# A change to a kernel

A Trainium2 kernel in raw Bass. Each change is traced through the code before it is run; then its result is given, and at the end why.

## The inputs

From the reference program:

~~~python
D_MODEL = 1024
BATCH = 1
SEQ = 512
DEPTH = 1
ROPE_THETA = 500000.0
NORM_EPS = 1e-6
BLOCK_Q = 128
MLA_HEADS = 8
MLA_NOPE_DIM = 64
MLA_ROPE_DIM = 32
MLA_QK_DIM = MLA_NOPE_DIM + MLA_ROPE_DIM
MLA_V_DIM = 64
MLA_Q_RANK = 384
MLA_KV_RANK = 256
MLA_WIDTH = MLA_HEADS * MLA_V_DIM
DIFF_HEADS = 4
DIFF_HEAD_DIM = 64
DIFF_V_DIM = 2 * DIFF_HEAD_DIM
DIFF_ROT_DIM = DIFF_HEAD_DIM // 4
DIFF_QK_WIDTH = DIFF_HEADS * 2 * DIFF_HEAD_DIM
DIFF_WIDTH = DIFF_HEADS * DIFF_V_DIM
N_BRANCHES = 2
IN_SIZES = (MLA_Q_RANK, MLA_KV_RANK, MLA_ROPE_DIM, DIFF_QK_WIDTH, DIFF_QK_WIDTH, DIFF_WIDTH, N_BRANCHES * D_MODEL)
IN_WIDTH = MLA_Q_RANK + MLA_KV_RANK + MLA_ROPE_DIM + 2 * DIFF_QK_WIDTH + DIFF_WIDTH + N_BRANCHES * D_MODEL
FFN_HIDDEN = ((-(-8 * D_MODEL // 3) + 255) // 256) * 256
CHUNK = 64
EPS = 1e-6
ATT_HEADS = 16
ATT_KV_HEADS = 2
HEAD_DIM = 64
ATT_GROUP = ATT_HEADS // ATT_KV_HEADS
ATT_WIDTH = ATT_HEADS * HEAD_DIM
KV_WIDTH = ATT_KV_HEADS * HEAD_DIM
def setup_inputs(seed=0):
    out = dict(first_inputs(seed))
    for name, value in second_inputs(seed + 1).items():
        if name != "x":
            out[name + "_2"] = value
    return out
def setup_inputs(seed=0):
    import zlib
    import numpy as np
    out = dict(_drawn_inputs(seed))
    spreads = {}
    factors = {'norm_mix_g': 3.063,
     'b_gate': 3.195,
     'mla_q_norm_g': 8.0,
     'mla_kv_norm_g': 8.0,
     'diff_lambda_k1': 8.0,
     'diff_lambda_q2': 8.0,
     'diff_subln_g': 6.647,
     'norm_ffn_g': 3.972,
     'norm_final_g': 2.842,
     'norm_g_2': 3.021,
     'b_merge_2': 24.562,
     'att_sinks_2': 64.0,
     'sg_b_2': 2.905,
     'sg_ln_g_2': 8.0,
     'sg_ln_b_2': 29.666}
    for name, (base, spread) in spreads.items():
        noise = np.random.default_rng([zlib.crc32(name.encode()), seed]).standard_normal(out[name].shape)
        drawn = base * np.exp(spread * noise) if base else spread * noise
        out[name] = __import__('jax').numpy.asarray(drawn.astype(out[name].dtype))
    for name, factor in factors.items():
        out[name] = (out[name] * factor).astype(out[name].dtype)
    return out
~~~

## The kernel

This version passes the check below. Parts that the changes do not touch are left out, as marked.

~~~python
import math
from contextlib import ExitStack
import concourse.bass as bass
from concourse import mybir
ALU = mybir.AluOpType
ACT = mybir.ActivationFunctionType
AX = mybir.AxisListType
F32 = mybir.dt.float32
F32R = mybir.dt.float32r
I32 = mybir.dt.int32
P = 128
S = 512
TT = S // P
D = 1024
KD = D // P
# ... lines 16 to 35 left out
COUNTS = [("lat", 4), ("dv", 2), ("qn", 2), ("qp", 1), ("kn", 2), ("mv", 1), ("dk", 2), ("dq", 2),
# ... lines 37 to 39 left out
          ("sgo", 4), ("wo", 7)]
# ... lines 41 to 55 left out
SUM_SLOT = {"out": {"P6": 0, "P7": 1, "P4": 0}, "prod0": {"P6": 0, "P5": 1, "P7": 2, "P4": 0}, "wo": {"P6": 0, "P7": 1, "P4": 0}}
SUM_SLOT["prod1"] = SUM_SLOT["prod0"]
SUM_LOADS = {"out": 0, "prod0": 6, "prod1": 14, "wo": 22}
SUM_WHOLE = {"out": {"P7": 4, "P6": 5, "P4": 6}, "prod0": {"P7": 6, "P5": 6, "P6": 7, "P4": 8}, "wo": {"P7": 4, "P6": 5, "P4": 6}}
SUM_WHOLE["prod1"] = SUM_WHOLE["prod0"]
GROUPED = ("out", "prod0", "prod1", "wo")
ORDER = {n: ("P1", "P2", "P6", "P7", "P5", "P4", "P3") if n == "out" else PRODUCTS for n in GROUPED}
PRODUCT = {U0[n] + i: (n, p) for n in GROUPED for i, p in enumerate(ORDER[n])}
SUMMED_AT = {n: 4 * i for i, n in enumerate(GROUPED)}
SUM_HI_AT = {"out": 0, "prod0": 4, "prod1": 16, "wo": 28}
# ... lines 66 to 76 left out
AT_AT = H_AT + KF - PLAIN0
SG_AT = AT_AT + KD
Y_AT = SG_AT + KD
# ... lines 80 to 137 left out
def mla_tiles(p):
    h, ts = p // 3, MLA_TILES[p % 3]
    at = [P * sum(t + 1 for t in ts[:i]) for i in range(len(ts))]
    return [(4 * h + t, t, slice(a, a + P * (t + 1))) for t, a in zip(ts, at)]
# ... lines 142 to 159 left out
def build(nc, A):
    with ExitStack() as ctx:
# ... lines 162 to 185 left out
        tmp = keep("tmp", [P, 2, S])
# ... lines 187 to 213 left out
        with ExitStack() as b2:
# ... lines 215 to 223 left out
            gu = b2keep("gu", [P, KD, S])
# ... lines 225 to 256 left out
        def row_scratch(i):
            return (tmp if i < 3 else last_sum)[:, :, :]
# ... lines 259 to 317 left out
        merged, chunk_hi_made, chunk_lo_made, silu_made, h_made = sems(
            "merged chunk_hi_made chunk_lo_made silu_made h_made")
        x_gained, down_squared, x3_made = sems("x_gained down_squared x3_made")
        (sum_landed, half_made, p1_kept, product_kept, s_summed, op_hi_made, op_made) = sems(
            "sum_landed half_made p1_kept product_kept s_summed op_hi_made op_made")
# ... lines 323 to 331 left out
        t1_landed, sm_summed = sems("t1_landed sm_summed")
        (y_sum, fin_squared, pre_made, fin_rooted, fin_made, fin_made_act) = sems(
            "y_sum fin_squared pre_made fin_rooted fin_made fin_made_act")
# ... lines 335 to 345 left out
        def quarter(n, half, side):
            m, k0 = {"out": (wout, 0), "wo": (wo2, 0)}.get(n) or (w_down, 8 * int(n[-1]))
            return m[:, k0 + half:k0 + 8:2, 512 * side:512 * side + 512]
        def raw_sum(u):
            n, p = PRODUCT[u]
            if p == "P5" and n in ("out", "wo"):
                return stage[:, u % 2, :] if n == "out" else t1_y[:, :]
            return {"out": osum, "wo": tsum}.get(n, sums)[:, SUM_SLOT[n][p], :]
# ... lines 354 to 411 left out
        def _(sp):
# ... lines 413 to 487 left out
            for u in range(U0["q2"], U0["wo"]):
# ... lines 489 to 502 left out
            u = U0["wo"]
# ... lines 504 to 525 left out
        def _(pool):
# ... lines 527 to 530 left out
            pool.memset(tmp[:, 0, 0:P], 0.0).then_inc(pool_chain, 1)
            pool.memset(tmp[:, 1, :], 0.0).then_inc(pool_chain, 1)
            pool.memset(halfpi, math.pi / 2).then_inc(pool_chain, 1)
            pool.wait_ge(pool_chain, 4)
            pool.affine_select(out=tmp[:, 0, 0:P], in_=tmp[:, 0, 0:P], compare_op=ALU.is_ge, fill=NEG, base=0,
                               pattern=[[-1, P]], channel_multiplier=1).then_inc(consts_made, 1)
            wv = tmp[:, 1, :].rearrange("p (e n) -> p e n", e=2)
# ... lines 538 to 543 left out
            G = nc.gpsimd
            linked = [4]
            def linked_after(ins):
                linked[0] += 1
                ins.then_inc(pool_chain, 1)
                pool.wait_ge(pool_chain, linked[0])
            pool.wait_ge(sincos_made, 2)
            pool.wait_ge(xr_spread, 1)
            pool.wait_ge(lat_scaled, 2 * TT)
            for i in range(2):
                linked_after(G.tensor_tensor(rope_d[:, i, :], rope_d[:, i, :], xr_b[:, :], ALU.mult))
            for n in range(2 * DH):
                dst = dk[:, n, :] if n < DH else dq[:, n % 2, :]
                t = tmp[:, n % 2, :]
                pool.wait_ge(d_swapped, n + 1)
                linked_after(G.tensor_tensor(dst, dst, rope_d[:, 0, :], ALU.mult))
                linked_after(G.tensor_tensor(t, t, rope_d[:, 1, :], ALU.mult))
                G.tensor_tensor(dst, dst, t, ALU.add).then_inc(d_roped, 1)
            v, y, t = diff_var, diff_rstd, diff_nt
            for hd in range(DH):
                pool.wait_ge(o_squared, TT * (hd + 1))
                linked_after(G.tensor_scalar(v, diff_ssq, 1.0 / DV, EPS, ALU.mult, ALU.add))
                if hd:
                    pool.wait_ge(o_scaled, TT * hd)
                linked_after(G.tensor_scalar(y.bitcast(I32), v.bitcast(I32), -0.5, float(0x5f3759df),
                                             ALU.mult, ALU.add))
                for step in range(3):
                    linked_after(G.tensor_tensor(t, y, y, ALU.mult))
                    linked_after(G.tensor_tensor(t, t, v, ALU.mult))
                    linked_after(G.tensor_scalar(t, t, -0.5, 1.5, ALU.mult, ALU.add))
                    if step < 2:
                        linked_after(G.tensor_tensor(y, y, t, ALU.mult))
                    else:
                        G.tensor_tensor(y, y, t, ALU.mult).then_inc(diff_rstd_made, 1)
                        pool.wait_ge(diff_rstd_made, hd + 1)
            def block_into(out, signal, n, half, side, add=False):
                out = out.rearrange("p (k n) -> p k n", k=4)
                (pool.dma_start(out, quarter(n, half, side), accum_op=ALU.add) if add else
                 pool.dma_start(out, quarter(n, half, side))).then_inc(signal, 16)
            u = U0["out"]
            pool.wait_ge(diff_pv_done, 4 * DH)
            for i in range(2):
                block_into(osum[:, i, :], sum_landed, "out", 0, 1)
            pool.wait_ge(sum_landed, 16 * 2)
            for i in range(2):
                block_into(osum[:, i, :], sum_landed, "out", 1, 1, add=True)
            pool.wait_ge(sum_landed, 16 * 4)
            block_into(osum[:, 0, :], sum_landed, "out", 0, 0, add=True)
            pool.wait_ge(w_landed[u % 2], landed_count(u + 4))
            block_into(stage[:, u % 2, :], t1_landed, "out", 0, 1, add=True)
            pool.wait_ge(w_lo_made, unit_of("out", "P6") + 1)
            pool.wait_ge(sum_landed, 16 * 5)
            block_into(osum[:, 0, :], sum_landed, "out", 1, 0, add=True)
            for g in range(GROUPS):
                n = f"prod{g}"
                pool.wait_ge(w_lo_made, ffn_unit(1) + 1 if g == 0 else unit_of("prod0", "P4") + 1)
                block_into(sums[:, 2, :], sum_landed, n, 0, 1)
                block_into(sums[:, 0, :], sum_landed, n, 0, 1)
                block_into(sums[:, 1, :], sum_landed, n, 0, 0)
                pool.wait_ge(sum_landed, 16 * (SUM_LOADS[n] + 3))
                block_into(sums[:, 2, :], sum_landed, n, 1, 1, add=True)
                block_into(sums[:, 0, :], sum_landed, n, 1, 1, add=True)
                block_into(sums[:, 1, :], sum_landed, n, 0, 1, add=True)
                pool.wait_ge(sum_landed, 16 * (SUM_LOADS[n] + 6))
                block_into(sums[:, 0, :], sum_landed, n, 0, 0, add=True)
                pool.wait_ge(w_lo_made, unit_of(n, "P6") + 1)
                pool.wait_ge(sum_landed, 16 * (SUM_LOADS[n] + 7))
                block_into(sums[:, 0, :], sum_landed, n, 1, 0, add=True)
            pool.wait_ge(consts_landed, 80)
            for p in range(WIN_STEPS + 2):
                if p < WIN_PIECES:
                    h, c = window_head(p % 8, 0), 2 * (p % 4)
                    j = 16 * (p // 8 % 2) + h
                    pool.wait_ge(win_max_made, p + 1)
                    G.tensor_tensor(dsink[:, c:c + 2], sinkb[:, h:h + 3:2], nm2[:, j:j + 3:2], ALU.add
                                    ).then_inc(sink_diff, 1)
                if 1 <= p <= WIN_PIECES:
                    q = p - 1
                    j0, c = 0 if q // 8 else P, 2 * (q % 4)
                    pool.wait_ge(rden_made, q + 1)
                    G.tensor_scalar(prob2[:, q % 4, 256 + j0:512], prob2[:, q % 4, 256 + j0:512], rden2[:, c + 1:c + 2],
                                    None, ALU.mult).then_inc(win_p_ready, 1)
                for u, m in WIN_STREAM.banks.get(p - 1, ()):
                    n = 2 * (u - U0["zs"]) + m
# ... lines 628 to 633 stand in the diff
                block_into(tsum[:, i, :], sum_landed, n, 0, 1)
# ... lines 635 to 646 stand in the diff
        @block.scalar
        def _(act):
            act.dma_start(rows[0:ROWS[0][1], :], row_source(ROWS[0][0])).then_inc(first_row_landed, 16)
            act.wait_ge(ident_made, 1)
            nc.scalar.activation(fin_root[:, 5:6], ident[:, 0:1], ACT.Copy)
            def hi(u):
                s = u % 2
                src, k, w = unit_source(u)
                raw = stage[:, s, 0:k * w]
                if u in PRODUCT and src is None:
                    n, p = PRODUCT[u]
                    raw = raw_sum(u)
                    if p == "P5" and n in ("out", "wo"):
                        act.wait_ge(t1_landed, 16 if n == "out" else 48)
                    else:
                        act.wait_ge(sum_landed, 16 * (SUM_LOADS[n] + SUM_WHOLE[n][p]))
                else:
                    act.wait_ge(w_landed[s], landed_count(u))
                if u >= 2:
                    act.wait_ge(w_used, u - 1)
                nc.scalar.activation(w_hi[:, s, 0:k * w], raw, ACT.Copy).then_inc(w_hi_made, 1)
            def bank(u, b):
                g, m = group_of(u) + b // 2, b % 2
                by, count = FULL[g, m]
                if by == "first":
                    act.wait_ge(first_bank_full, count)
                else:
                    act.wait_ge(w_used, count)
                return ps_mm[:, 2 * pair_of(g) + m, :]
            def hi_half(u, h):
                s = u % 2
                src, k, w = unit_source(u)
                act.wait_ge(w_landed[s], landed_count(u))
                if u >= 2:
                    act.wait_ge(w_used, u - 1)
                n = k * w // 2
                ins = nc.scalar.activation(w_hi[:, s, h * n:(h + 1) * n], stage[:, s, h * n:(h + 1) * n], ACT.Copy)
                if h:
                    ins.then_inc(w_hi_made, 1)
            def squares(src, out, acc, signal):
                nc.scalar.activation(out, src, ACT.Square, accum_out=acc).then_inc(signal, 1)
            def norm_hi_chunk(row, base, k):
                act.wait_ge(norm_turned, base + k + 1)
                nc.scalar.activation(act_hi[:, k, :], side_bank(k), ACT.Copy, scale=gain(row, k)).then_inc(norm_hi, 1)
            def norm_hi_chunks(row, base):
                for k in range(KD):
                    norm_hi_chunk(row, base, k)
            def gate_bank(u, m, c):
                g = (gates, gates_b)[c // 8][:, c % 8, :]
                act.wait_ge(bank_free, freed(u, m))
                nc.scalar.activation(g, g, ACT.Tanh, scale=0.5,
                                     bias=hcol[:, ROW0["b_gate"] + c:ROW0["b_gate"] + c + 1]).then_inc(gates_made, 1)
            def diff_bank(u, m):
                n = 2 * (u - U0["dk"]) + m
                if n < DH:
                    nc.scalar.activation(dk[:, n, :], bank(u, m), ACT.Copy).then_inc(bank_free_act, 1)
                else:
                    if n >= DH + 2:
                        act.wait_ge(qd_lo_made, 2 * (n - DH - 1))
                    nc.scalar.activation(dq[:, n % 2, :], bank(u, m), ACT.Copy, scale=DD ** -0.5
                                         ).then_inc(bank_free_act, 1)
            def diff_q_hi(hd):
                act.wait_ge(d_roped, DH + hd + 1)
                for e in range(2):
                    rr = slice(e * DD, e * DD + DD)
                    nc.scalar.activation(qd[rr, 2 * hd + e, :], dq[rr, hd % 2, :], ACT.Copy).then_inc(qd_hi_made, 1)
            def diff_k_hi(hd):
                act.wait_ge(d_roped, hd + 1)
                act.wait_ge(s_full, 6 * hd + 6)
                nc.scalar.activation(kd_hi[:, 2 * hd, :], dk[:, hd, :], ACT.Copy).then_inc(kd_hi_made, 1)
            def part_squares(i, t, kind, src, out, signal):
                c = 8 * kind + 4 * i + t
                squares(src[:, t, 512 * i:512 * i + 512], out, part[:, c:c + 1], signal)
            def first_pair(m, signal):
                nc.scalar.activation(act_hi[:, 0, 2 * m * P:2 * (m + 1) * P].rearrange("p (t n) -> p t n", t=2),
                                     ps_mm[:, 2 * m:2 * m + 2, 0:P], ACT.Copy, scale=col[:, 0:1]).then_inc(signal, 1)
            def first_chunk(k):
                cc = slice(QR * k, QR * k + QR)
                act.wait_ge(first_landed[k], 16)
                nc.scalar.activation(w_hi[:, 0, cc], stage[:, 0, cc], ACT.Copy
# ... lines 727 to 741 left out
            for t in range(TT):
# ... lines 743 to 746 left out
                squares(x_in[:, t, :], tmp[:, :, :].rearrange("p a n -> p (a n)"), ssq[:, 12 + t:13 + t], norm_squared)
# ... lines 748 to 755 left out
            def latent_squares(n, t, a, b):
# ... lines 757 to 759 left out
                squares(lat[:, t, a:b], tmp[:, 0, 0:b - a], ssq[:, 4 * (n // 4) + t:4 * (n // 4) + t + 1], lat_squared)
# ... lines 761 to 798 left out
            for p in range(MLA_STEPS + 3):
                if p > LAG and (p - LAG - 1) % 3 == 2 and p - LAG - 1 < NP:
                    h = (p - LAG - 1) // 3
                    rr = slice((h % 2) * MV, (h % 2) * MV + MV)
# ... lines 803 to 919 left out
            def ffn_squares(n, t):
# ... lines 921 to 925 left out
                part_squares(n, t, 0, res, tmp[:, t % 2, :], norm_squared)
# ... lines 927 to 945 left out
            for j in range(KF // 2):
# ... lines 947 to 962 left out
                if j < 4 * GROUPS:
# ... lines 964 to 968 left out
                    act.wait_ge(s_summed, j + 1)
# ... lines 970 to 975 left out
            def down_squares(n, t):
                for kind in range(2):
# ... lines 978 to 986 left out
                    squares(src, tmp[:, kind, :], part[:, c:c + 1], down_squared)
# ... lines 988 to 1002 left out
            for i in range(4):
                if i:
                    hi(uq2 + i + 2)
                for m in range(2):
                    n = 2 * i + m
                    act.wait_ge(q2_roped, n + 1)
                    for e in range(2):
                        rr = slice(e * AD, e * AD + AD)
                        nc.scalar.activation(q_split[rr, 2 * n + e, :], prob2[rr, m, :], ACT.Copy
                                             ).then_inc(q2_hi_made, 1)
            def z_bank(u, m):
# ... lines 1014 to 1017 left out
                nc.scalar.activation(tmp[:, m, :], gu[:, n, :], ACT.Tanh, scale=0.5
# ... lines 1019 to 1071 left out
            for i in range(4):
                u = U0["u2"] + i
                hi(u + 1)
                for m in range(2):
                    c = 2 * i + m
                    act.wait_ge(bank_free, freed(u, m))
                    nc.scalar.activation(tmp[:, m, :], tmp[:, m, :], ACT.Gelu).then_inc(gelu_made, 1)
# ... lines 1079 to 1089 left out
            for t in range(TT):
                nc.scalar.activation(tmp[:, :, :].rearrange("p a n -> p (a n)"), vs[:, t, :], ACT.Square,
# ... lines 1092 to 1106 left out
            for g in range(8):
# ... lines 1108 to 1111 left out
                nc.scalar.activation(at_hi[:, g, :], tmp[:, g % 2, :], ACT.Copy).then_inc(chunk_hi_made, 1)
                sig_bank(u, m, gu, g, ROW0["b_merge_2"] + 8 + g)
            def sums_hi(i):
                act.wait_ge(s_summed, SUMMED_AT["wo"] - 4 + i + 1)
                nc.scalar.activation(sy_hi[:, i, :, :].rearrange("p a n -> p (a n)"),
                                     tmp[:, :, :].rearrange("p a n -> p (a n)"), ACT.Copy).then_inc(op_hi_made, 1)
            for i in range(4):
# ... lines 1119 to 1122 left out
                for m in range(2):
                    c = 2 * i + m
                    if c == KD - 1:
                        hi(U0["wo"] + 1)
                    act.wait_ge(y_sum, c + 1)
                    nc.scalar.activation(act_hi[:, c, :], gu[:, c, :], ACT.Copy).then_inc(chunk_hi_made, 1)
            sums_hi(3)
            def fin_squares(i, t):
                pos = FIN_SQUARES.index((i, t))
                p = ("P2", "P4")[t // 2] if i == 0 else ("P3", "P5")[t // 2]
                act.wait_ge(product_kept, kept_at("wo", p) + t % 2 + 1)
                part_squares(i, t, 0, res, tmp[:, t % 2, :], fin_squared)
                act.wait_ge(fin_squared, pos + 1)
            nc.scalar.activation(fin_root[:, 4:5], halfpi, ACT.Sqrt)
            u = U0["wo"]
            keep_first("wo", 0, p1_y)
            hi(u + 2)
            keep_first("wo", 1, p1_y)
# ... lines 1141 to 1171 left out
        def _(dve):
            V = nc.vector
            chain = [0]
            def link(ins):
                chain[0] += 1
                ins.then_inc(dve_chain, 1)
                return chain[0]
            def after(n):
                dve.wait_ge(dve_chain, n)
# ... lines 1181 to 1239 left out
            def first_pair(m, signal):
                cc = slice(2 * m * P, 2 * (m + 1) * P)
# ... lines 1242 to 1245 left out
            def first_chunk(k):
                cc = slice(QR * k, QR * k + QR)
# ... lines 1248 to 1259 left out
            V.tensor_copy(causal_r[:, :], tmp[:, 0, 0:P]).then_inc(masks_made, 1)
            V.tensor_copy(window_r[:, :, :], tmp[:, 1, :].rearrange("p (e n) -> p e n", e=2)).then_inc(masks_made, 1)
# ... lines 1262 to 1331 left out
            rr = slice(MN, MQ)
            src = side_bank(5)[MN:MQ, :]
            t = tmp[rr, 1, :]
            after(link(V.stream_shuffle(t, src, swap16)))
            after(link(V.tensor_tensor(t, t, rope_m[rr, 1, :], ALU.mult)))
            after(link(V.tensor_tensor(tmp[rr, 0, :], src, rope_m[rr, 0, :], ALU.mult)))
            after(link(V.tensor_tensor(tmp[rr, 0, :], tmp[rr, 0, :], t, ALU.add)))
            for h in range(MH):
                V.tensor_copy(km[MN:MQ, h, :], tmp[rr, 0, :]).then_inc(kpe_spread, 1)
# ... lines 1341 to 1345 left out
            def rope_bank(u, m, dst, tab, swap, scale=1.0, signal=None, count=None):
                src = bank(u, m)
                t = tmp[:, m, :]
# ... lines 1349 to 1387 left out
            def diff_q_lo(hd):
                for e in range(2):
                    rr, other = slice(e * DD, e * DD + DD), slice((1 - e) * DD, (1 - e) * DD + DD)
# ... lines 1391 to 1398 left out
            for p in range(MLA_STEPS + 3):
# ... lines 1400 to 1415 left out
                if p > LAG and (p - LAG - 1) % 3 == 2 and p - LAG - 1 < NP:
                    h = (p - LAG - 1) // 3
                    rr = slice((h % 2) * MV, (h % 2) * MV + MV)
# ... lines 1419 to 1424 left out
                for u, m in MLA_STREAM.banks.get(p, ()):
# ... lines 1426 to 1429 left out
                    V.stream_shuffle(tmp[:, n % 2, :], dk[:, n, :] if n < DH else dq[:, n % 2, :], swap8
# ... lines 1431 to 1506 left out
            def merge_lo(c):
                dve.wait_ge(chunk_hi_made, MERGED_AT + c + 1)
                V.scalar_tensor_tensor(out=mg_lo[:, c, :], in0=gates[:, c, :], scalar=0.5,
                                       in1=mg_hi[:, c, :].bitcast(F32), op0=ALU.mult, op1=ALU.subtract
                                       ).then_inc(chunk_lo_made, 1)
            def merged_sums(i):
                even, odd, a, b, out = gates[:, 2 * i, :], gates[:, 2 * i + 1, :], slice(0, 2 * P), slice(2 * P, S), row_scratch(i)
                dve.wait_ge(merged, 2 * i + 2)
                if 0 < i < 3:
                    dve.wait_ge(op_made, i)
                if i == 3:
                    dve.wait_ge(w_used, U0["out"])
                link(V.tensor_tensor(out[:, 1, a], even[:, a], even[:, b], ALU.subtract))
                after(link(V.tensor_tensor(out[:, 0, a], even[:, b], odd[:, b], ALU.subtract)))
                after(link(V.tensor_tensor(out[:, 0, b], out[:, 0, a], even[:, a], ALU.subtract)))
                V.tensor_tensor(out[:, 1, b], odd[:, a], out[:, 0, b], ALU.add).then_inc(sm_summed, 1)
            def merged_sums_lo(i):
                dve.wait_ge(op_hi_made, i + 1)
                dve.wait_ge(chunk_lo_made, MERGED_AT + 2 * i + 2)
                V.scalar_tensor_tensor(out=sm_lo[:, i, :, :].rearrange("p a n -> p (a n)"),
                                       in0=row_scratch(i).rearrange("p a n -> p (a n)"), scalar=0.5,
                                       in1=sm_hi[:, i, :, :].bitcast(F32).rearrange("p a n -> p (a n)"),
                                       op0=ALU.mult, op1=ALU.subtract).then_inc(op_made, 1)
# ... lines 1530 to 1566 left out
            right, left, up, down = slice(512, D), slice(0, 512), slice(0, 2), slice(2, 4)
# ... lines 1568 to 1611 left out
            def spread_p1():
                dve.wait_ge(p1_kept, 2 * GROUPS + 2)
                dve.wait_ge(product_kept, 12 * GROUPS + 12)
                right, left = slice(512, D), slice(0, 512)
                for tt, cc, op in ((slice(0, 2), right, ALU.subtract), (slice(2, 4), right, ALU.subtract),
                                   (slice(2, 4), left, ALU.add)):
                    link(V.tensor_tensor(res[:, tt, cc], res[:, tt, cc], xacc[:, :, :], op))
                after(chain[0])
            def operands(j):
# ... lines 1621 to 1625 left out
                V.tensor_tensor(ssum[:, 3, :], sl[:, 1, 0:2 * P], ssum[:, 1, :], ALU.add).then_inc(s_summed, 1)
# ... lines 1627 to 1632 left out
                dve.wait_ge(s_summed, j + 1)
                V.tensor_tensor(s_lo[:, pr, S1:S4 + 1, :], ssum[:, :, :], s_hi[:, pr, S1:S4 + 1, :].bitcast(F32),
                                ALU.subtract).then_inc(op_made, 1)
            for j in range(KF // 2):
                ug, g = ffn_unit(2 * j), group_behind(j)
                uu = ffn_unit(2 * j + 1)
                if 0 < j <= 4 * GROUPS:
                    dve.wait_ge(op_made, SUMMED_AT["prod0"] + j)
# ... lines 1641 to 1647 left out
                for m in range(2):
                    V.tensor_tensor(tmp[:, m, :], bank(uu, m), xr_b[:, :], ALU.mult).then_inc(bank_free, 1)
                    dve.wait_ge(bank_free, freed(uu, m))
                    dve.wait_ge(silu_made, 2 * j + m + 1)
                    V.tensor_tensor(sl[:, m, :], sl[:, m, :], tmp[:, m, :], ALU.mult).then_inc(h_made, 1)
                    if j >= 4 * GROUPS:
                        c = 2 * j + m - PLAIN0
                        dve.wait_ge(chunk_hi_made, H_AT + c + 1)
                        V.tensor_tensor(h_lo[:, c, :], sl[:, m, :], h_hi[:, c, :].bitcast(F32), ALU.subtract
                                        ).then_inc(chunk_lo_made, 1)
# ... lines 1658 to 1672 left out
            def down_gains(n, tokens=slice(0, TT)):
                for t in range(TT)[tokens]:
                    gain_row(n, t, slice(512 * n, 512 * n + 512))
# ... lines 1676 to 1682 left out
            down_rows(0, slice(0, TT))
# ... lines 1684 to 1687 left out
            down_rows(1, slice(0, 2))
            down_gains(0)
            down_rows(1, slice(2, 3))
            down_gains(1, slice(0, 2))
            down_rows(1, slice(3, 4))
            down_gains(1, slice(2, 4))
# ... lines 1694 to 1710 left out
            def q_rests(n):
                for e in range(2):
                    rr, other = slice(e * AD, e * AD + AD), slice((1 - e) * AD, (1 - e) * AD + AD)
# ... lines 1714 to 1735 left out
            halves = (slice(0, AD), slice(AD, 2 * AD))
# ... lines 1737 to 1771 left out
            for p in range(WIN_STEPS + 2):
                if p > LAG + 1 and (p - LAG - 1) % 2 == 0 and p - LAG - 1 <= NP:
# ... lines 1774 to 1778 left out
                    for odd in range(2):
                        rr = slice(odd * AD, odd * AD + AD)
                        g = gz[rr, c0:c0 + 2, b * P:b * P + P]
                        V.tensor_tensor(g, ps_o[rr, 256 * odd:256 * odd + 256].rearrange("p (c n) -> p c n", c=2), g,
# ... lines 1783 to 1805 left out
                    V.tensor_tensor(keys(pt2_lo[:, q % 2, :]), keys(ps_t[:, :]), keys(pt2_hi[:, q % 2, :].bitcast(F32)),
                                    ALU.subtract).then_inc(win_pt_lo_made, 1)
                for u, m in WIN_STREAM.banks.get(p, ()):
                    normed(gu[:, 2 * (u - U0["zs"]) + m, :], u, m)
                for h in range(2):
                    for u in WIN_STREAM.started(p - 3 - h):
                        lo_half(u + 1, h)
            for i in range(4):
                u = U0["u2"] + i
                lo(u + 1)
                for m in range(2):
                    dve.wait_ge(z_gated, KD) if i == 0 else dve.wait_ge(u_gated, 2 * i + m - 1)
                    normed(tmp[:, m, :], u, m)
                for m in range(2):
                    c = 2 * i + m
                    dve.wait_ge(gelu_made, c + 1)
                    V.scalar_tensor_tensor(out=gu[:, c, :], in0=tmp[:, m, :], scalar=0.5, in1=gu[:, c, :],
                                           op0=ALU.mult, op1=ALU.mult).then_inc(u_gated, 1)
                for c in (2 * i, 2 * i + 1):
                    dve.wait_ge(chunk_hi_made, AT_AT + c + 1)
                    V.tensor_tensor(at_lo[:, c, :], gz[:, c, :], at_hi[:, c, :].bitcast(F32), ALU.subtract
                                    ).then_inc(chunk_lo_made, 1)
            for i in range(4):
                u = U0["vs"] + i
                lo(u + 1)
                for t in range(TT if i % 2 else 0):
                    n = 4 * (i // 2) + t
                    dve.wait_ge(gelu_made, 8 + n + 1)
                    V.tensor_reduce(vsum[:, n:n + 1], vs[:, t, 512 * (i // 2):512 * (i // 2) + 512], AX.X, ALU.add
                                    ).then_inc(bank_free, 1)
            dve.wait_ge(bank_free, freed(U0["ga"] - 1, 3))
            after(link(V.tensor_reduce(mean, vsum[:, 0:8].rearrange("p (i t) -> p t i", i=2), AX.X, ALU.add)))
            after(link(V.tensor_scalar(mean, mean, 1.0 / D, None, ALU.mult)))
            V.tensor_scalar(nmean, mean, -1.0, None, ALU.mult).then_inc(vs_summed, 1)
            lo(U0["ga"] + 1)
            def layer_norm(t):
                c0 = link(V.tensor_scalar(vs[:, t, :], vs[:, t, :], mean[:, t:t + 1], rstd[:, t:t + 1], ALU.subtract,
                                          ALU.mult))
                after(c0)
                after(link(V.tensor_tensor(vs[:, t, :], vs[:, t, :], lng_b[:, :], ALU.mult)))
                V.tensor_tensor(vs[:, t, :], vs[:, t, :], lnb_b[:, :], ALU.add).then_inc(vs_normed, 1)
            dve.wait_ge(vs_squared, TT)
            rsqrt(TT, 1.0 / D)
            dve.wait_ge(ln_landed, 32)
            for i in range(4):
                u = U0["ga"] + i
                if i:
                    lo(u + 1)
                layer_norm(i)
                dve.wait_ge(chunk_lo_made, AT_AT + KD)
                for m in range(2):
                    normed(gz[:, 2 * i + m, :], u, m)
            for i in range(4):
                u = U0["att"] + i
                lo(u + 1)
                for m in range(2):
                    c = 2 * i + m
                    dve.wait_ge(sig_made, c + 1)
                    V.tensor_tensor(gz[:, c, :], bank(u, m), gz[:, c, :], ALU.mult).then_inc(bank_free, 1)
            dve.wait_ge(sgb_landed, 16)
            for g in range(8):
                if g % 2 == 0:
                    lo(U0["gs"] + g // 2 + 1)
                dve.wait_ge(mix_full, g + 1)
                tb = tmp[:, g % 2, :]
                if g >= 2:
                    dve.wait_ge(chunk_lo_made, SG_AT + g - 1)
                after(link(V.tensor_tensor(tb.rearrange("p (b n) -> p b n", b=TT),
                                           side_bank(g).rearrange("p (b n) -> p b n", b=TT),
                                           sgb_b[:, g:g + 1, :].broadcast_to([P, TT, P]), ALU.add)))
                V.tensor_tensor(tb, tb, gu[:, g, :], ALU.mult).then_inc(mix_gated, 1)
                dve.wait_ge(chunk_hi_made, SG_AT + g + 1)
                V.tensor_tensor(at_lo[:, g, :], tb, at_hi[:, g, :].bitcast(F32), ALU.subtract).then_inc(chunk_lo_made, 1)
                normed(gu[:, g, :], U0["gs"] + g // 2, g % 2)
            def chunk_lo(c):
                dve.wait_ge(chunk_hi_made, Y_AT + c + 1)
                V.tensor_tensor(act_lo[:, c, :], gu[:, c, :], act_hi[:, c, :].bitcast(F32), ALU.subtract
                                ).then_inc(chunk_lo_made, 1)
            def sums_lo(i):
                dve.wait_ge(op_hi_made, SUM_HI_AT["wo"] + i + 1)
# ... lines 1886 to 1900 stand in the diff
                if i:
                    sums_lo(i - 1)
                for m in range(2):
                    c = 2 * i + m
                    dve.wait_ge(sig_made, KD + c + 1)
                    V.tensor_tensor(gu[:, c, :], bank(u, m), gu[:, c, :], ALU.mult).then_inc(bank_free, 1)
                    dve.wait_ge(bank_free, freed(u, m))
# ... lines 1908 to 1914 stand in the diff
            lo(U0["wo"] + 2)
            def fin_norm(t0, n):
                ts = slice(t0, t0 + n)
                v, y, sq = var[:, 4 + t0:4 + t0 + n], rstd[:, ts], newton[:, ts]
                made = 4 if t0 == 2 else 5 + t0
                last = part[:, ts] if t0 >= 2 else part[:, 4 + t0:4 + t0 + n]
                dve.wait_ge(fin_squared, 4 + (2 if t0 == 2 else 3 + t0))
                link(V.scalar_tensor_tensor(out=v, in0=last, scalar=1.0 / D, in1=var[:, ts], op0=ALU.mult, op1=ALU.add))
                dve.wait_ge(fin_rooted, made - 2)
                after(link(V.reciprocal(y, fin_root[:, ts])))
                after(link(V.tensor_tensor(sq, y, y, ALU.mult)))
                after(link(V.scalar_tensor_tensor(out=sq, in0=sq, scalar=-0.5, in1=v, op0=ALU.mult, op1=ALU.mult)))
                V.scalar_tensor_tensor(out=y, in0=sq, scalar=1.5, in1=y, op0=ALU.add, op1=ALU.mult
                                       ).then_inc(rstd_made, 1)
            def scale_right(t):
                dve.wait_ge(product_kept, kept_at("wo", "P5" if t >= 2 else "P3") + t % 2 + 1)
                dve.wait_ge(rstd_made, 4 if t >= 2 else 5 + t)
                V.scalar_tensor_tensor(out=res[:, t, right], in0=res[:, t, right], scalar=rstd[:, t:t + 1],
                                       in1=final_g[:, right], op0=ALU.mult, op1=ALU.mult).then_inc(fin_made, 1)
            def gain_left(t):
                dve.wait_ge(product_kept, kept_at("wo", "P2" if t < 2 else "P4") + t % 2 + 1)
                V.tensor_tensor(gained(t, 0), res[:, t, left], final_g[:, left], ALU.mult).then_inc(x_gained, 1)
            def first_parts(t0, parts, n):
                dve.wait_ge(fin_squared, 2 * n)
                V.tensor_scalar(var[:, t0:t0 + 2], parts, 1.0 / D, EPS, ALU.mult, ALU.add).then_inc(pre_made, 1)
                dve.wait_ge(pre_made, n)
            u = U0["wo"]
            keep_product("wo", "P6")
            dve.wait_ge(p1_kept, 2 * GROUPS + 4)
            spread(p1_y, down, left, ALU.add)
            lo(u + 3)
            keep_product("wo", "P2")
            spread(p1_y, down, right, ALU.subtract)
            lo(u + 4)
            keep_product("wo", "P7")
            dve.wait_ge(product_kept, kept_at("wo", "P6") + 2)
            spread(p1_y, up, right, ALU.subtract)
            lo(u + 5)
            keep_product("wo", "P5")
            dve.wait_ge(fg_landed, 16)
            gain_left(0)
            lo(u + 6)
            gain_left(1)
            first_parts(0, part[:, 0:2], 1)
            first_parts(2, part[:, 6:8], 2)
            keep_product("wo", "P4")
            gain_left(2)
            gain_left(3)
            fin_norm(2, 2)
            keep_product("wo", "P3", (0,))
            scale_right(2)
            scale_right(3)
            keep_product("wo", "P3", (1,))
            fin_norm(0, 1)
            fin_norm(1, 1)
            scale_right(0)
            scale_right(1)
        @block.tensor
        def _(pe):
            T = nc.tensor
            PASSES = ((0, 0), (0, 1), (1, 0))
            def bank_due(g, m):
                if g >= 2:
                    if g - 2 in ACT_FREED:
                        pe.wait_ge(bank_free_act, act_freed(g - 2, m))
                    else:
                        pe.wait_ge(bank_free, dve_freed(g - 2, m))
            def unit(u, s, bank_slot, due, kind, k, w, acts, a=0, b=None, chunk_waits=None, w_by_chunk=False,
                     begin_chunk=None):
                per = 3 * k if kind == "F" else 6 * k
                b = 2 * per if b is None else b
                if a == 0 and not w_by_chunk:
                    pe.wait_ge(w_lo_made, u + 1)
                order = range(a, b)
                if chunk_waits is not None:
                    order = sorted(order, key=lambda n: (n % (3 * k)) // 3)
                    due(0)
                    due(1)
                full_at = [max(i for i, n in enumerate(order) if n // per == m) if any(n // per == m for n in order)
                           else None for m in range(2)]
# ... lines 1995 to 2142 left out
            for p in range(MLA_STEPS):
# ... lines 2144 to 2164 left out
                if q >= 0:
# ... lines 2166 to 2171 left out
                    hh = slice((h // 2) * 2 * MV, (h // 2 + 1) * 2 * MV)
# ... lines 2173 to 2255 left out
            def product(u, between=None):
# ... lines 2257 to 2261 left out
                for j, ks in parts:
# ... lines 2263 to 2274 left out
                    for kk in ks:
                        if n in ("out", "wo") and p in ("P1", "P2"):
                            pe.wait_ge(chunk_lo_made, (MERGED_AT if n == "out" else Y_AT) + 2 * kk + (1 if p == "P1" else 2))
                        else:
                            pe.wait_ge(op_made, 4 * GROUPED.index(n) + kk + 1)
# ... lines 2280 to 2328 left out
            for i in range(4):
                if i < 2:
                    pe.wait_ge(chunk_lo_made, H_AT + sum(DOWN_K[0][:i + 1]))
# ... lines 2332 to 2365 left out
            for p in range(WIN_STEPS):
                if p < NP:
# ... lines 2368 to 2372 left out
                    ends = slice(0, 4, 3) if b else slice(3, 4)
# ... lines 2374 to 2418 left out
            pe.wait_ge(chunk_lo_made, AT_AT + KD)
# ... lines 2420 to 2422 left out
            for g in range(8):
                if g >= 4:
                    pe.wait_ge(chunk_lo_made, SG_AT + g - 3)
# ... lines 2426 to 2430 left out
            pe.wait_ge(chunk_lo_made, SG_AT + 8)
            for i in range(4):
                straight(U0["sgo"] + i, "F", (at_hi, at_lo))
            for u in range(U0["wo"], NU):
# ... lines 2435 to 2470 left out
~~~

## The check

Each version is built for the chip and then run in the instruction-level simulator with its race detector on. The run must end, and the outputs must be finite and agree with the reference within bounds. A version can fail by a data race, a semaphore race, a deadlock, NaN or inf, wrong values, a read of memory that it has not written, or a refusal by the build. The simulator fills memory that was never written with NaN and refuses most reads of bytes that still belong to an earlier tile. The race detector takes semaphore waits and drains, with what follows from them, as order. Queue order serves between TensorE's matmuls and transposes, except in the row-tile case below; on another engine it does not order a compute instruction's write after an earlier compute instruction's read, whatever the distance. It also counts as data races, when nothing orders them, two engines on one PSUM bank and 32-partition quadrant, reads included; two matmuls from different row tiles of one tiling mode into one bank and quadrant; and two Pool instructions in which different Q7 cores both read or both write the same 16 partitions, the cores being counted from each operand's start partition. A wait on an engine's compute instruction covers its earlier compute instructions. Most reads of SBUF or PSUM bytes last written under another tensor's name are refused, padding included.

## Change 1, to the kernel above

~~~diff
--- before.py
+++ after.py
@@ -628,6 +628,17 @@
                     pool.wait_ge(z_tanh, n + 1)
                     linked_after(G.tensor_scalar(tmp[:, m, :], tmp[:, m, :], 1.0, None, ALU.add))
                     G.tensor_tensor(gu[:, n, :], tmp[:, m, :], gu[:, n, :], ALU.mult).then_inc(z_gated, 1)
+            def row_sums(i):
+                even, odd, a, b = gu[:, 2 * i, :], gu[:, 2 * i + 1, :], slice(0, 2 * P), slice(2 * P, S)
+                pool.wait_ge(y_sum, 2 * i + 2)
+                if i:
+                    pool.wait_ge(op_made, SUMMED_AT["wo"] + i)
+                else:
+                    pool.wait_ge(chunk_lo_made, SG_AT + KD)
+                linked_after(G.tensor_tensor(tmp[:, 1, a], even[:, a], even[:, b], ALU.subtract))
+                linked_after(G.tensor_tensor(tmp[:, 0, a], even[:, b], odd[:, b], ALU.subtract))
+                linked_after(G.tensor_tensor(tmp[:, 0, b], tmp[:, 0, a], even[:, a], ALU.subtract))
+                G.tensor_tensor(tmp[:, 1, b], odd[:, a], tmp[:, 0, b], ALU.add).then_inc(s_summed, 1)
             n, loads = "wo", SUM_LOADS["wo"]
             pool.wait_ge(mix_gated, 8)
             for i in range(2):
@@ -635,12 +646,17 @@
             pool.wait_ge(sum_landed, 16 * (loads + 2))
             for i in range(2):
                 block_into(tsum[:, i, :], sum_landed, n, 1, 1, add=True)
+            row_sums(0)
             pool.wait_ge(sum_landed, 16 * (loads + 4))
             block_into(tsum[:, 0, :], sum_landed, n, 0, 0, add=True)
+            row_sums(1)
             pool.wait_ge(s_summed, SUMMED_AT["wo"] - 4 + 2)
+            pool.wait_ge(chunk_lo_made, Y_AT + 4)
             block_into(t1_y[:, :], t1_landed, n, 0, 0)
+            row_sums(2)
             pool.wait_ge(t1_landed, 32)
             block_into(t1_y[:, :], t1_landed, n, 0, 1, add=True)
+            row_sums(3)
             pool.wait_ge(w_lo_made, unit_of(n, "P6") + 1)
             pool.wait_ge(sum_landed, 16 * (loads + 5))
             block_into(tsum[:, 0, :], sum_landed, n, 1, 0, add=True)
@@ -1886,15 +1902,6 @@
                 V.tensor_tensor(sy_lo[:, i, :, :].rearrange("p a n -> p (a n)"), tmp[:, :, :].rearrange("p a n -> p (a n)"),
                                 sy_hi[:, i, :, :].bitcast(F32).rearrange("p a n -> p (a n)"), ALU.subtract
                                 ).then_inc(op_made, 1)
-            def row_sums(i):
-                even, odd, a, b = gu[:, 2 * i, :], gu[:, 2 * i + 1, :], slice(0, 2 * P), slice(2 * P, S)
-                dve.wait_ge(y_sum, 2 * i + 2)
-                if i:
-                    dve.wait_ge(op_made, SUMMED_AT["wo"] + i)
-                link(V.tensor_tensor(tmp[:, 1, a], even[:, a], even[:, b], ALU.subtract))
-                after(link(V.tensor_tensor(tmp[:, 0, a], even[:, b], odd[:, b], ALU.subtract)))
-                after(link(V.tensor_tensor(tmp[:, 0, b], tmp[:, 0, a], even[:, a], ALU.subtract)))
-                V.tensor_tensor(tmp[:, 1, b], odd[:, a], tmp[:, 0, b], ALU.add).then_inc(s_summed, 1)
             for i in range(4):
                 u = U0["sgo"] + i
                 lo(u + 1)
@@ -1908,7 +1915,6 @@
                     V.tensor_tensor(gu[:, c, :], gu[:, c, :], gz[:, c, :], ALU.add).then_inc(y_sum, 1)
                     if c < KD - 1:
                         chunk_lo(c)
-                row_sums(i)
             lo(U0["wo"] + 1)
             chunk_lo(KD - 1)
             sums_lo(3)
~~~

### Trace

1. The diff, hunk by hunk.
 - Pool gains `row_sums(i)`: it reads `gu[:, 2i]` and `gu[:, 2i+1]`, writes both planes of `tmp`, waits on `y_sum`, `op_made` and `chunk_lo_made`, and increments `pool_chain` and `s_summed`.
 - Pool's "wo" sequence: calls 0 to 3 stand between the weight-sum DMAs into `tsum` and `t1_y`, and a wait `chunk_lo_made >= Y_AT + 4` precedes the first `t1_y` load.
 - VectorE loses its `row_sums` definition.
 - VectorE loses the call at the end of each of four loop trips.

2. Operands. `tmp` and `gu` are SBUF tensors that Pool already uses in `G.tensor_tensor(gu[:, n, :], tmp[:, m, :], gu[:, n, :], ALU.mult)`. No PSUM operand appears, so the Trainium skill's rule in the PSUM page that GpSimd cannot reach PSUM is not touched. The slices `a` = 0:256 and `b` = 256:512 give [128, 256] for every input and output. All operands start at partition 0, so Q7 core k handles the same 16 partitions in each instruction.

3. The chain inside one call. Does Pool read its own unfinished output? `linked` starts at 4, after `pool.wait_ge(pool_chain, 4)`, and each `linked_after` raises it by one and waits for that value. Instruction 1 writes `tmp[1, a]` and is waited for. Instruction 2 writes `tmp[0, a]` and is waited for. Instruction 3 reads `tmp[0, a]`, writes `tmp[0, b]` and is waited for. Instruction 4 reads `tmp[0, b]`, writes `tmp[1, b]` and increments `s_summed`. Every internal read follows a wait on its producer. The sums and operand order match the removed VectorE code.

4. Counts. `SUMMED_AT` is 0, 4, 8, 12, so "wo" has 12. `s_summed` takes 8 increments from the feed-forward groups, since "out" uses `sm_summed`. Calls 0 to 3 give 9, 10, 11, 12. ScalarE's `sums_hi(i)` waits for `12 - 4 + i + 1`, that is 9 to 12, so the numbers agree. The producer changes from VectorE to Pool at 9. Can Pool's 9 arrive before VectorE's 8? Pool first waits `y_sum >= 2`, raised by VectorE long after the feed-forward, and a wait on an engine's compute instruction covers its earlier compute instructions. The increments are ordered.

5. Call 0 and the old contents of `tmp`. Previous users are the eight `tb` steps: VectorE writes `tb`, ScalarE copies it to `at_hi`, VectorE subtracts it into `at_lo` with a `chunk_lo_made` increment. The new branch waits `chunk_lo_made >= SG_AT + KD`, the value after g = 7. Each `at_lo` first waited `chunk_hi_made >= SG_AT + g + 1`, so the ScalarE reads are covered too. Write after read closes for both engines.

6. Inputs of call 0. `y_sum >= 2` follows the final adds into `gu` chunks 0 and 1. For call i the wait 2i + 2 is the count after chunk 2i + 1; for i = 3 it is 8, the last add. No read is early.

7. Calls 1 to 3 overwrite `tmp`. Call 1 waits `op_made >= 13`. The count before "wo" is 12, so 13 is `sums_lo(0)`, which reads `tmp` after `op_hi_made >= 28 + 1`, hence after `sums_hi(0)`. Call 2 waits for 14 and call 3 for 15. Instruction 4 of the previous call is also behind that wait, through `s_summed`, `sums_hi` and `sums_lo`. Thus every overwrite follows both readers.

8. Does `sums_lo` on VectorE still follow the Pool write? Its printed wait is `op_hi_made`. ScalarE increments that after its copy, which came after `s_summed`, so the Pool write is ordered before it by transitivity. The lost VectorE program order is not needed.

9. The `t1_y` load. Formerly `s_summed >= 10` came from VectorE and so also implied its `chunk_lo(0)` to `chunk_lo(3)`. Now it comes from Pool and implies only the sums. If `t1_y` overlays `gu` chunks 0 to 3 (its declaration is left out), would the DMA run over a `chunk_lo` read? The new wait `chunk_lo_made >= Y_AT + 4` follows `chunk_lo(3)`, and each `chunk_lo` waited for ScalarE's `chunk_hi_made`. The `s_summed` wait covers Pool's own reads of those chunks. Both sets of readers are ordered ahead of the load. Calls 2 and 3 read chunks 4 to 7, past the 2048 elements that a four-block load fills from such a start.

10. Can the new places on Pool make a cycle? Call 0 needs `y_sum` 2: VectorE's trip 0 has no `sums_lo`. VectorE trip 1 needs `sums_lo(0)`, hence ScalarE's `sums_hi(0)`, hence call 0; Pool reaches call 0 after DMA waits at `loads + 2` that depend on nothing in this loop. Call 1 needs `sums_lo(0)` and `y_sum` 4, with `sum_landed` at `loads + 4` in front, already issued. The `chunk_lo_made` wait needs `chunk_lo(3)` of trip 1, which precedes trip 2. Call 2 needs trip 2's `sums_lo(1)`, fed by call 1. Call 3 needs `t1_landed` 32 from a load already issued, and `sums_lo(2)`, fed by call 2. The places of `sums_hi(0..2)` in ScalarE's loop are left out; its code is unchanged.

11. The fifth sum load now stands after call 0. ScalarE's `hi(U0["wo"] + 1)` at c = 7 may need `sum_landed` at `loads + 5`. That load waits only for call 0, satisfied by `y_sum` 2, several trips earlier. After call 3 Pool waits for `w_lo_made` of P6, while `sums_hi(3)` and `sums_lo(3)` need only call 3. The order runs forward without a loop.

12. Later writers of `tmp` and `gu`. ScalarE's `fin_squares` and `keep_first` come after its own `sums_hi(3)`, behind `s_summed` 12, which covers all Pool calls. VectorE's later writes come after `sums_lo(3)`, whose wait implies the same. A sync-engine DMA whose target overlays `gu` and which waits only for a VectorE increment ahead of `sums_lo(3)` could lose cover; those lines are left out, and no printed line shows such an overlay.

13. Weighing. The riskiest new access is Pool's first write of `tmp[:, 1, a]` in call 0, closed by `pool.wait_ge(chunk_lo_made, SG_AT + KD)`; the next is the `t1_y` load, closed by the added `Y_AT + 4` wait. Counts, arithmetic and progress agree. The forecast is that the version passes, with the remaining doubt in the unprinted overlays.

Verdict before the run: it passes the check (chance of passing: 85 in 100).

### Result

The version passed the check. It also gave the right result on a Trainium2 chip.

## Why change 1 passed

A near version failed with a data race:

~~~text
RaceCondition: Single-core race (core 0)
WRITE(t1_y) without proper synchronization with prior op READ(gu) which is DVE instruction #1173, but this WRITE is only synchronized with DVE instructions through #1172. The current op is SDMA packets on SWDGE queue 0 (qPoolDynamic) engines 0,1,2,3,4,5,6,7,8,9,10,11,12,13,14,15 (#28 on engine 0).
Prior Instruction I-5070 : DVE TensorTensor wait:S[chunk_hi_made]>=34 out=[dt.float32r@act_lo_set+1536:[[4096, 128], [1, 512]]] in=[dt.float32@gu_set+1536:[[4096, 128], [1, 512]], dt.float32@act_hi_set+1536:[[4096, 128], [1, 512]]] op=AluOpType.subtract  update:S[chunk_lo_made]++1
[cut]
~~~

From that version to this one:

~~~diff
--- before.py
+++ after.py
@@ -652,4 +652,5 @@
             row_sums(1)
             pool.wait_ge(s_summed, SUMMED_AT["wo"] - 4 + 2)
+            pool.wait_ge(chunk_lo_made, Y_AT + 4)
             block_into(t1_y[:, :], t1_landed, n, 0, 0)
             row_sums(2)
~~~

The weak point is the first load `block_into(t1_y[:, :], t1_landed, n, 0, 0)`. In the near version it raced with a VectorE read of `gu_set+1536`, which at 512 elements per chunk is chunk 3: `chunk_lo(3)`, matching `wait:S[chunk_hi_made]>=34`. So `t1_y` shares bytes with `gu`.

While VectorE made the sums, its second `row_sums` stood after `chunk_lo(3)`, so `s_summed` 10 covered that read; a wait on an engine's compute instruction covers its earlier compute instructions, by the stated check. With the sums on Pool, the same count reaches VectorE only through Pool's waits. `y_sum >= 4` ends at the add just before `chunk_lo(3)`, and `op_made >= 13` lies earlier in that trip. That fits "only synchronized with DVE instructions through #1172" against a read at #1173.

The single differing line, `pool.wait_ge(chunk_lo_made, Y_AT + 4)`, waits for `chunk_lo(3)` itself. ScalarE's reads of those chunks are covered too, because `chunk_lo` first waits `chunk_hi_made`. The other order holds as well: `chunk_lo_made >= SG_AT + KD` guards `tmp` before call 0, and `op_made` 13, 14 and 15 guard it before calls 1 to 3. The chip run gave the right result; the near version on a chip is not run.

The trace in hindsight. Step 9 decided it: it named the overlay, the lost VectorE cover and the wait that restores it. Two of its supporting statements are false. Step 9 says the Pool count "implies only the sums"; through `y_sum >= 4` it also covers VectorE up to #1172, so `chunk_lo(0)` to `chunk_lo(2)` stayed covered and, of VectorE's `chunk_lo` reads, only `chunk_lo(3)` was exposed. Step 11 says "That load waits only for call 0"; `pool.wait_ge(sum_landed, 16 * (loads + 4))`, that is 416, stands directly before it. Neither alters the outcome. Steps 9, 10 and 12 rested on left-out lines. The message settles that `t1_y` meets `gu` chunk 3; the pass settles the progress and later-overlay doubts for the simulator.

To carry over. When work that increments a semaphore moves to another engine, check which reads the old engine's earlier instructions covered for each waiter, above all before a DMA into memory that shares bytes with them.
